# A change to a kernel

A Trainium2 kernel in Tile. Each change is traced through the code before it is run; then its result is given, and at the end why.

## The inputs

From the reference program:

~~~python
D_MODEL = 2048
BATCH = 1
SEQ = 256
DEPTH = 2
N_MIXERS = 2
NORM_EPS = 1e-6
SSD_EXPAND = 2
SSD_D_INNER = SSD_EXPAND * D_MODEL
SSD_HEAD_DIM = 64
SSD_N_HEADS = SSD_D_INNER // SSD_HEAD_DIM
SSD_N_GROUPS = 8
SSD_HEADS_PER_GROUP = SSD_N_HEADS // SSD_N_GROUPS
SSD_D_STATE = 128
SSD_CONV_WIDTH = 4
SSD_CHUNK = 128
SSD_CONV_DIM = SSD_D_INNER + 2 * SSD_N_GROUPS * SSD_D_STATE
SSD_IN_DIM = SSD_D_INNER + SSD_CONV_DIM + SSD_N_HEADS
DA_N_HEADS = 16
DA_HEAD_DIM = D_MODEL // DA_N_HEADS // 2
DA_V_DIM = 2 * DA_HEAD_DIM
Q_BLOCK = 128
D_FF = -(-8 * D_MODEL // (3 * 256)) * 256
kernel_name = "hybrid_ssd_diffattn_sandwich"
_drawn_inputs = setup_inputs
def setup_inputs(seed: int = 0) -> dict:
    key = jax.random.key(seed)
    ks = jax.random.split(key, 24)
    n_ssd = (DEPTH + 1) // 2
    n_att = DEPTH // 2
    f32 = jnp.float32
    def nrm(k, shape, scale):
        return jax.random.normal(k, shape, f32) * scale
    def gain(k, shape):
        return 1.0 + 0.02 * jax.random.normal(k, shape, f32)
    dt = jnp.exp(jax.random.uniform(ks[12], (n_ssd, SSD_N_HEADS), f32)
                 * (math.log(0.1) - math.log(0.001)) + math.log(0.001))
    return {
        "x": jax.random.normal(ks[0], (BATCH, SEQ, D_MODEL), f32),
        "norm_mix_pre": gain(ks[1], (DEPTH, D_MODEL)),
        "norm_mix_post": gain(ks[2], (DEPTH, D_MODEL)),
        "norm_ffn_pre": gain(ks[3], (DEPTH, D_MODEL)),
        "norm_ffn_post": gain(ks[4], (DEPTH, D_MODEL)),
        "ffn_w_gate": nrm(ks[5], (DEPTH, D_MODEL, D_FF), D_MODEL ** -0.5),
        "ffn_w_up": nrm(ks[6], (DEPTH, D_MODEL, D_FF), D_MODEL ** -0.5),
        "ffn_w_down": nrm(ks[7], (DEPTH, D_FF, D_MODEL), D_FF ** -0.5),
        "ssd_w_in": nrm(ks[8], (n_ssd, D_MODEL, SSD_IN_DIM), D_MODEL ** -0.5),
        "ssd_conv_w": nrm(ks[9], (n_ssd, SSD_CONV_WIDTH, SSD_CONV_DIM), SSD_CONV_WIDTH ** -0.5),
        "ssd_conv_b": nrm(ks[10], (n_ssd, SSD_CONV_DIM), 0.02),
        "ssd_dt_bias": dt + jnp.log(-jnp.expm1(-dt)),
        "ssd_a_log": jnp.log(jax.random.uniform(ks[11], (n_ssd, SSD_N_HEADS), f32, 1.0, 16.0)),
        "ssd_d": gain(ks[13], (n_ssd, SSD_N_HEADS)),
        "ssd_norm": gain(ks[14], (n_ssd, SSD_D_INNER)),
        "ssd_w_out": nrm(ks[15], (n_ssd, SSD_D_INNER, D_MODEL), SSD_D_INNER ** -0.5),
        "da_w_qkv": nrm(ks[16], (n_att, D_MODEL, 3 * D_MODEL), D_MODEL ** -0.5),
        "da_lambda_q1": nrm(ks[17], (n_att, DA_HEAD_DIM), 0.1),
        "da_lambda_k1": nrm(ks[18], (n_att, DA_HEAD_DIM), 0.1),
        "da_lambda_q2": nrm(ks[19], (n_att, DA_HEAD_DIM), 0.1),
        "da_lambda_k2": nrm(ks[20], (n_att, DA_HEAD_DIM), 0.1),
        "da_subln": gain(ks[21], (n_att, DA_V_DIM)),
        "da_w_out": nrm(ks[22], (n_att, D_MODEL, D_MODEL), D_MODEL ** -0.5),
    }
def setup_inputs(seed=0):
    import zlib
    import numpy as np
    out = dict(_drawn_inputs(seed))
    spreads = {}
    factors = {'norm_ffn_post': 3.293,
     'ssd_d': 10.078,
     'da_lambda_k1': 11.421,
     'da_lambda_q2': 4.13,
     'da_lambda_k2': 6.134,
     'da_subln': 40.672}
    for name, (base, spread) in spreads.items():
        noise = np.random.default_rng([zlib.crc32(name.encode()), seed]).standard_normal(out[name].shape)
        drawn = base * np.exp(spread * noise) if base else spread * noise
        out[name] = __import__('jax').numpy.asarray(drawn.astype(out[name].dtype))
    for name, factor in factors.items():
        out[name] = (out[name] * factor).astype(out[name].dtype)
    return out
~~~

## The kernel

This version passes the check below. Parts that the changes do not touch are left out, as marked.

~~~python
import math
from collections import deque
from contextlib import ExitStack
import concourse.bass as bass
import concourse.tile as tile
from concourse import mybir
from concourse._compat import with_exitstack
from concourse.masks import make_causal_mask, make_identity, make_upper_triangular
F32 = mybir.dt.float32
F32R = mybir.dt.float32r
AF = mybir.ActivationFunctionType
ALU = mybir.AluOpType
AX = mybir.AxisListType
P = 128
S = 256
NT = 2
D = 2048
KD = D // P
DI = 4096
NH = 64
FF = 5632
NFC = FF // 512
EPS = 1e-6
LAMBDA_INIT = 0.8 - 0.6 * math.exp(-0.3)
NEG = -1e30
WARM = 15
LAG = 4
LAG2 = 2
SEVEN = (2, 4, 6)
SEVEN_G = (2, 3, 4, 6)
SEVEN_F = (3, 2, 4, 6)
PARTS = [((10, 0, 1), (20, 0, 21, 1, 2, 3), {0: (21, 2), 2: (0, 21, 2)}),
# ... lines 33 to 35 left out
def trunk_kernel(ctx, tc, x_rows, x_cols, vec_cols, vec64, post_rows, lam_rows,
# ... lines 37 to 39 left out
    PSUM = bass.MemoryType.PSUM
    const = ctx.enter_context(tc.tile_pool(name="const", bufs=1))
    small = ctx.enter_context(tc.tile_pool(name="small", bufs=2))
    gapp = ctx.enter_context(tc.tile_pool(name="gapp", bufs=1))
    gap1 = gapp.tile([P, 8], F32, name="gap1")
    nc.gpsimd.memset(gap1, 0.0)
    mpool = ctx.enter_context(tc.tile_pool(name="mpool", bufs=2))
    actp = ctx.enter_context(tc.tile_pool(name="actp", bufs=8))
    rawp = ctx.enter_context(tc.tile_pool(name="rawp", bufs=3))
    ssd_ctx = ExitStack()
    hlA = ssd_ctx.enter_context(tc.tile_pool(name="hlA", bufs=4))
    accp = ctx.enter_context(tc.tile_pool(name="accp", bufs=4, space=PSUM))
    auxp = ctx.enter_context(tc.tile_pool(name="auxp", bufs=4, space=PSUM))
    dramp = ctx.enter_context(tc.tile_pool(name="dramp", bufs=1, space=bass.MemoryType.DRAM))
    def aux(name):
        return auxp.tile([P, 512], F32, tag="aux", name=name)
    ident = const.tile([P, P], F32, name="ident")
    make_identity(nc, ident)
    cols = const.tile([P, vec_cols.shape[1]], F32, name="cols")
    nc.scalar.dma_start(cols, vec_cols)
    o = 0
    def take(n):
        nonlocal o
        o += n
        return cols[:, o - n:o]
# ... lines 65 to 70 left out
    mhalf = const.tile([P, 1], F32, name="mhalf")
    nc.vector.memset(mhalf, -0.5)
    table = const.tile([P, 1], F32, name="table")
    nc.scalar.activation(table, mhalf, AF.Exp)
    def rstd_of(ss, n, name, eps=EPS):
        w = ss.shape[1]
        ms = small.tile([P, w], F32, tag=f"ms{w}", name=f"ms_{name}", bufs=4)
        nc.vector.tensor_scalar(ms, ss, 1.0 / n, eps, op0=ALU.mult, op1=ALU.add)
        r = small.tile([P, w], F32, tag=f"rs{w}", name=f"rs_{name}", bufs=6)
        e = mhalf if w == 1 else mhalf.to_broadcast([P, w])
        nc.gpsimd.tensor_tensor(r, ms, e, op=ALU.pow)
        return r
    gap0 = const.tile([P, 88], F32, name="gap0")
    nc.gpsimd.memset(gap0, 0.0)
    xT = [const.tile([P, 4, 2, S], F32R, name=f"xT{n}") for n in range(4)]
    xT_hi, xT_lo = [x[:, :, 0] for x in xT], [x[:, :, 1] for x in xT]
    def x_stat(kt, t):
        sl = slice(t * P, (t + 1) * P)
        return xT_hi[kt // 4][:, kt % 4, sl], xT_lo[kt // 4][:, kt % 4, sl]
# ... lines 90 to 93 left out
    def raw_tile():
        deep[1] += 1
        if deep[0] and deep[1] % 5 in (1, 3):
            return mpool.tile([P, 4, 512], F32, tag="m", name="rawm")
        return rawp.tile([P, 4, 512], F32, tag="raw", name="raw")
    def load(src):
        raw = rawp.tile([P, 4, 512], F32, tag="raw", name="raw")
        nc.sync.dma_start(raw, src)
        return raw
    fine = [1]
    def prep(raw, scale=None):
# ... lines 105 to 107 left out
        hi = hl[0].tile([P, w, 512], F32R, tag="hi", name=f"hi{i}")
        lo = hl[0].tile([P, w, 512], F32R, tag="lo", name=f"lo{i}")
# ... lines 110 to 121 left out
    def halves(src, scale=None, raw=None):
        raw = load(src) if raw is None else raw
        w = hl[1]
        for e in range(0, 4, w):
            hi, lo = prep(raw[:, e:e + w], scale and scale[e:e + w])
            for k in range(0, w, 2):
                yield hi[:, k:k + 2], lo[:, k:k + 2]
    deferred = []
    step_no = [0]
    def later(k, fn):
        at = step_no[0] + k
        i = len(deferred)
        while i and deferred[i - 1][0] > at:
            i -= 1
        deferred.insert(i, (at, fn))
    def tick():
        step_no[0] += 1
        while deferred and deferred[0][0] <= step_no[0]:
            deferred.pop(0)[1]()
    def lookup(dct, key):
        while key not in dct:
            deferred.pop(0)[1]()
        return dct[key]
    def flush(keep=0):
        while len(pending) > keep:
            pending.popleft()()
    def mv(blocks, stat, evac, lag, scale=None, loaded=(), cut=False):
        acc = {}
        last = 2 * len(blocks) - 1
        def run(i, t, hi, lo):
            if i == 0:
                acc[t] = accp.tile([P, 512], F32, tag="acc", name="acc")
            end = cut and i == last and t == 1
            if end:
                evac(t, acc[t])
            for cs in (slice(0, 256), slice(256, 512)) if end else (slice(0, 512),):
                if end:
                    acc[t] = accp.tile([P, 512], F32, tag="acc", name="acc")
                for j in range(2):
                    xh, xl = stat(i, j, t)
                    for q, (a, b) in enumerate(((xh, hi), (xh, lo), (xl, hi))):
                        nc.tensor.matmul(acc[t][:, cs], a, b[:, j, cs],
                                         start=((i == 0 or end) and j == 0 and q == 0),
                                         stop=(i == last - (cut and t == 1 and not end) and j == 1 and q == 2))
                if end:
                    evac(t, acc[t], cs)
            if i == last and not end:
                evac(t, acc[t])
        for b, src in enumerate(blocks):
            raw = loaded[b] if b < len(loaded) else None
            sc = scale(2 * b) + scale(2 * b + 1) if scale else None
            for i, (hi, lo) in enumerate(halves(src, sc, raw), 2 * b):
                run(i, 0, hi, lo)
                pending.append(lambda i=i, hi=hi, lo=lo: run(i, 1, hi, lo))
                flush(lag)
                tick()
    def mvs(jobs, order, stat, lag):
        acc = {}
        def run(job, i, t, hi, lo):
            blocks, evac = jobs[job]
            last = 2 * len(blocks) - 1
            if i == 0:
                acc[job, t] = accp.tile([P, 512], F32, tag="acc", name="acc")
            for j in range(2):
                xh, xl = stat(i, j, t)
                for q, (a, b) in enumerate(((xh, hi), (xh, lo), (xl, hi))):
                    nc.tensor.matmul(acc[job, t], a, b[:, j], start=(i == 0 and j == 0 and q == 0),
                                     stop=(i == last and j == 1 and q == 2))
            if i == last:
                evac(t, acc[job, t])
        for job, b in order:
            for i, (hi, lo) in enumerate(halves(jobs[job][0][b]), 2 * b):
                run(job, i, 0, hi, lo)
                pending.append(lambda job=job, i=i, hi=hi, lo=lo: run(job, i, 1, hi, lo))
                flush(lag)
                tick()
    def ws(blocks, evac):
        flush()
        acc = [accp.tile([P, 512], F32, tag="acc", name="acc") for _ in range(4)]
        last = 2 * len(blocks) - 1
        for i, (hi, lo) in enumerate(h for src in blocks for h in halves(src)):
            for ct in range(4):
                cs = slice(ct * P, (ct + 1) * P)
                for j in range(2):
                    kt = i * 2 + j
                    x = xT[kt // 4][:, kt % 4]
                    nc.tensor.matmul(acc[ct], hi[:, j, cs], x.rearrange("p a s -> p (a s)"),
                                     start=(i == 0 and j == 0), stop=False)
                    nc.tensor.matmul(acc[ct][:, :S], lo[:, j, cs], x[:, 0], start=False,
                                     stop=(i == last and j == 1))
                if i == last:
                    evac(ct, acc[ct][:, :S], acc[ct][:, S:])
            tick()
    def pair(blocks, stat, seven, form, done):
        flush()
        acc = {}
        end = len(blocks) - 1
        def mm(k, st, hi, lo, last):
            first = k not in acc
            if first:
                acc[k] = (auxp.tile([P, 512], F32, tag="aux", name="cp") if isinstance(k, str) else
                          accp.tile([P, 512], F32, tag="acc", name="acc"))
            for q, (a, b) in enumerate(((st[0], hi), (st[0], lo), (st[1], hi))):
                nc.tensor.matmul(acc[k], a, b, start=first and q == 0, stop=last and q == 2)
        ss = {}
        for kp, src in enumerate(blocks):
# ... lines 228 to 232 left out
            if kp not in seven:
                hi, lo = prep(raw)
                for t in range(NT):
                    for c, e in ((0, 2), (1, 0)):
                        for j in range(2):
                            mm((t, c), stat(kp, j, t), hi[:, e + j], lo[:, e + j], kp == end and j == 1)
                        if kp == end:
                            done(t, c, acc[(t, c)], ss)
                    tick()
                continue
            last = kp == seven[-1]
            hi, lo = prep(raw[:, 1:4])
            sh = hl[0].tile([P, 4, 512], F32R, tag="hi", name=f"sh{seq[0]}")
            sl = hl[0].tile([P, 4, 512], F32R, tag="lo", name=f"sl{seq[0]}")
            nc.vector.tensor_tensor(raw[:, 2], raw[:, 2], raw[:, 0], op=ALU.add)
            nc.scalar.copy(sh[:, 0], raw[:, 0])
            nc.scalar.copy(sh[:, 2], raw[:, 2])
            nc.vector.tensor_tensor(raw[:, 1], raw[:, 2], raw[:, 1], op=ALU.subtract)
            nc.scalar.copy(sh[:, 1], raw[:, 1])
            nc.vector.tensor_tensor(raw[:, 3], raw[:, 3], raw[:, 2], op=ALU.add)
            nc.scalar.copy(sh[:, 3], raw[:, 3])
            nc.vector.tensor_tensor(sl[:, 0:3], raw[:, 0:3], sh[:, 0:3].bitcast(F32), op=ALU.subtract)
            nc.vector.tensor_tensor(sl[:, 3], raw[:, 3], sh[:, 3].bitcast(F32), op=ALU.subtract)
            mm("p1", stat(kp, 0, 0), hi[:, 1], lo[:, 1], last)
            mm((0, 0), stat(kp, 1, 0), hi[:, 2], lo[:, 2], False)
            mm((0, 1), form(kp, 3), hi[:, 0], lo[:, 0], False)
            tick()
            mm("p6", form(kp, 2), sh[:, 2], sl[:, 2], last)
            mm("p5", form(kp, 1), sh[:, 1], sl[:, 1], last)
            mm("p7", form(kp, 0), sh[:, 0], sl[:, 0], last)
            mm((1, 0), stat(kp, 1, 1), sh[:, 3], sl[:, 3], False)
            tick()
            if last:
                s1, u, w, x = (t512(n) for n in ("s1", "su", "sw", "sx"))
                nc.scalar.copy(s1, acc["p1"])
                nc.vector.tensor_tensor(u, acc["p6"], s1, op=ALU.subtract)
                nc.vector.tensor_tensor(w, acc["p5"], u, op=ALU.add)
                nc.vector.tensor_tensor(u, acc["p7"], u, op=ALU.add)
                nc.vector.tensor_tensor(x, acc["p7"], w, op=ALU.add)
                ss.update({(0, 0): (s1, ALU.add), (0, 1): (w, ALU.add), (1, 0): (u, ALU.subtract), (1, 1): (x, ALU.add)})
    def split(dst_hi, dst_lo, src):
        nc.scalar.copy(dst_hi, src)
        nc.vector.tensor_tensor(dst_lo, src, dst_hi.bitcast(F32), op=ALU.subtract)
    def act_piece(src, name, scale=None):
        pt = aux(f"pt_{name}").rearrange("p (a b) -> p a b", a=4)
        for j in range(4):
            nc.tensor.transpose(pt[:, j], src[:, j * P:(j + 1) * P], ident)
        hi = actp.tile([P, 4, P], F32R, tag="acth", name=f"ah_{name}")
        lo = actp.tile([P, 4, P], F32R, tag="actl", name=f"al_{name}")
        if scale is None:
            split(hi, lo, pt)
        else:
            nc.scalar.activation(hi, pt, AF.Copy, scale=scale)
            nc.vector.scalar_tensor_tensor(lo, pt, scale, hi.bitcast(F32), op0=ALU.mult, op1=ALU.subtract)
        return hi, lo
    def row_sumsq(dst, src, junk):
        nc.scalar.activation(junk, src, AF.Square, accum_out=dst)
    def make_rstd_bc(dst, rs, diag):
        dgs = [diag() for _ in range(NT)]
        for t in range(NT):
            nc.gpsimd.tensor_scalar(dgs[t], ident, rs[t], None, op0=ALU.mult)
        def spread():
            pb = aux("pb")
            for t in range(NT):
                nc.tensor.matmul(pb[:, t * P:(t + 1) * P], ones, dgs[t], start=True, stop=True)
            nc.vector.tensor_copy(dst, pb[:, :S])
        return spread
    ones = const.tile([P, P], F32, name="ones")
    nc.gpsimd.memset(ones, 1.0)
    rstd_bc = const.tile([P, S], F32, name="rstd_bc")
    s4 = ssd_ctx.enter_context(tc.tile_pool(name="s4", bufs=5))
    s2 = ssd_ctx.enter_context(tc.tile_pool(name="s2", bufs=8))
    s1 = ssd_ctx.enter_context(tc.tile_pool(name="s1", bufs=2))
    pw_ = aux("pwarm")
    for _ in range(WARM):
        nc.tensor.matmul(pw_[:, :P], ones, ones, start=True, stop=True)
    z0_raw, xcs, xc_tiles = [], [], []
    for k2 in range(KD // 2):
        if k2 % 4 == 0:
            xc4 = mpool.tile([P, 4, 2, S], F32, tag="m", name="xc")
            xc_tiles.append(xc4)
        xcs.append(xc4[:, k2 % 4])
        nc.sync.dma_start(xcs[k2], x_cols[:, 2 * k2:2 * k2 + 2])
        if k2 < 6:
            if k2 % 2 == 0:
                z0_raw.append(rawp.tile([P, 4, 512], F32, tag="raw", name="raw"))
            ks = slice(k2 % 2 * 2, k2 % 2 * 2 + 2)
            nc.sync.dma_start(z0_raw[-1][:, ks], w_zxbc[0, k2 // 2][:, ks])
    x_made = set()
    def x_first(kt):
        if kt in x_made:
            return
        x_made.add(kt)
        xc = xcs[kt // 2][:, kt % 2]
        sc = pre_cols[0][:, kt:kt + 1]
        h = xT_hi[kt // 4][:, kt % 4]
        nc.scalar.activation(h, xc, AF.Copy, scale=sc)
        nc.vector.scalar_tensor_tensor(xT_lo[kt // 4][:, kt % 4], xc, sc, h.bitcast(F32),
                                       op0=ALU.mult, op1=ALU.subtract)
    def x_first_stat(i, j, t):
        x_first(2 * i + j)
        return x_stat(2 * i + j, t)
    dts = {}
    def dt_load():
        dts["raw"] = rawp.tile([P, KD, NH], F32, tag="raw", name="dtraw")
        nc.sync.dma_start(dts["raw"], w_dt)
    def dt_split():
        dts["w"] = []
        for e in range(2):
            w = hlA.tile([P, KD // 2, 2 * NH], F32R, tag=("hi", "lo")[e], name=f"dtw{e}")
            split(w[:, :, :NH], w[:, :, NH:], dts["raw"][:, e * KD // 2:(e + 1) * KD // 2])
            dts["w"].append(w)
    def dt_product():
        pdt = dts["p"] = accp.tile([P, 512], F32, tag="acc", name="pdt")
        for kt in range(KD):
            nc.tensor.matmul(pdt, dts["w"][kt // 8][:, kt % 8], xT[kt // 4][:, kt % 4].rearrange("p a s -> p (a s)"),
                             start=kt == 0, stop=kt == KD - 1)
    rs0, rh0 = [], []
    def squares(e):
        q = xc_tiles[e].rearrange("p a e s -> p (a e s)")
        for k in (0, 1024):
            nc.scalar.activation(q[:, k:k + 1024], q[:, k:k + 1024], AF.Square)
        for w in (1024, 512):
            nc.vector.tensor_tensor(q[:, :w], q[:, :w], q[:, w:2 * w], op=ALU.add)
        return q
    def row_stats():
        for kt in range(KD):
            x_first(kt)
        qa, qb = sq[0], squares(1)
        nc.vector.tensor_tensor(qa[:, :512], qa[:, :512], qb[:, :512], op=ALU.add)
        nc.vector.tensor_tensor(qa[:, :S], qa[:, :S], qa[:, S:2 * S], op=ALU.add)
        pss = aux("pss")
        for t in range(NT):
            nc.tensor.matmul(pss[:, t:t + 1], qa[:, t * P:(t + 1) * P], ones[:, :1], start=True, stop=True)
        for t in range(NT):
            rs0.append(rstd_of(pss[:, t:t + 1], D, f"in{t}"))
            r = const.tile([P, 1], F32, name=f"rh0_{t}")
            nc.vector.tensor_scalar(r, rs0[t], 0.5, None, op0=ALU.mult)
            rh0.append(r)
    sq = []
    cwh = s1.tile([P, 48, 4], F32, tag="cwh", name="cwh", bufs=1)
    cbh = s1.tile([P, 48], F32, tag="cbh", name="cbh", bufs=1)
    def halve():
        nc.vector.tensor_scalar(cwh, conv_w, 0.5, None, op0=ALU.mult)
        nc.vector.tensor_scalar(cbh, conv_b, 0.5, None, op0=ALU.mult)
    tri = s1.tile([P, P], F32, tag="tri", name="tri", bufs=1)
    make_upper_triangular(nc, tri, 1.0, diag=True)
    v64 = s1.tile([NH, 2], F32, tag="v64", name="v64", bufs=1)
    nc.scalar.dma_start(v64, vec64)
    def ht(tag, name):
        return s1.tile([NH, S], F32, tag=tag, name=name, bufs=1)
    dt_tok = s1.tile([P, 2, NH], F32, tag="dt_tok", name="dt_tok", bufs=1)
    ac_tok = s1.tile([P, 2, NH], F32, tag="ac_tok", name="ac_tok", bufs=1)
    ex_tok = s1.tile([P, 2, NH], F32, tag="ex_tok", name="ex_tok", bufs=1)
    acum_d = dramp.tile([NH, S], F32, name="acum_d")
    dtr, ta, tb, tcx = ht("dtr", "dtr"), ht("ta", "ta"), ht("tb", "tb"), ht("tc", "tcx")
    def dt_chain():
        p = dts["p"]
        nc.scalar.copy(ta, p[NH:, :S])
        nc.scalar.copy(dtr, p[:NH, S:])
        nc.vector.tensor_tensor(dtr, dtr, p[:NH, :S], op=ALU.add)
        nc.vector.tensor_tensor(dtr, dtr, ta, op=ALU.add)
        nc.vector.tensor_tensor(dtr, dtr, rstd_bc[:NH], op=ALU.mult)
        nc.vector.tensor_scalar(dtr, dtr, v64[:, 0:1], None, op0=ALU.add)
        nc.vector.scalar_tensor_tensor(ta, dtr, -1.0, dtr, op0=ALU.mult, op1=ALU.max)
        nc.scalar.activation(ta, ta, AF.Exp, scale=-1.0)
        nc.vector.tensor_scalar(tb, ta, 2.0, None, op0=ALU.add)
        nc.vector.reciprocal(tb, tb)
        nc.vector.tensor_tensor(ta, ta, tb, op=ALU.mult)
        nc.vector.tensor_tensor(tb, ta, ta, op=ALU.mult)
        nc.vector.tensor_scalar(tcx, tb, 1.0 / 17, 1.0 / 15, op0=ALU.mult, op1=ALU.add)
        for k in (13, 11, 9, 7, 5, 3, 1):
            nc.vector.tensor_tensor(tcx, tcx, tb, op=ALU.mult)
            nc.vector.tensor_scalar(tcx, tcx, 1.0 / k, None, op0=ALU.add)
        nc.vector.tensor_tensor(tcx, tcx, ta, op=ALU.mult)
        nc.vector.tensor_scalar(dtr, dtr, 0.0, None, op0=ALU.max)
        nc.vector.scalar_tensor_tensor(dtr, tcx, 2.0, dtr, op0=ALU.mult, op1=ALU.add)
        aexp = s1.tile([NH, 1], F32, tag="aexp", name="aexp", bufs=1)
        nc.scalar.activation(aexp, v64[:, 1:2], AF.Exp)
        nc.vector.tensor_scalar(ta, dtr, aexp, -1.0, op0=ALU.mult, op1=ALU.mult)
        onesh = s1.tile([NH, P], F32, tag="onesh", name="onesh", bufs=1)
        nc.gpsimd.memset(onesh, 1.0)
        for c in range(2):
            cs = slice(c * P, (c + 1) * P)
            nc.vector.tensor_tensor_scan(tb[:, cs], onesh, ta[:, cs], 0.0, op0=ALU.mult, op1=ALU.add)
        nc.scalar.activation(tcx[:, :P], tb[:, :P], AF.Exp, scale=-1.0, bias=tb[:, P - 1:P])
        nc.scalar.activation(tcx[:, P:], tb[:, P:], AF.Exp)
        nc.sync.dma_start(acum_d, tb)
    def dt_token():
        pq = aux("pdt_tok")
        for k, (src, dst) in enumerate(((dtr, dt_tok), (tb, ac_tok), (tcx, ex_tok))):
            for c in range(2):
                sl = slice((k * 2 + c) * NH, (k * 2 + c + 1) * NH)
                nc.tensor.transpose(pq[:, sl], src[:, c * P:(c + 1) * P], ident[:NH, :NH])
        for k, dst in enumerate((dt_tok, ac_tok, ex_tok)):
            nc.vector.tensor_copy(dst, pq[:, k * 2 * NH:(k + 1) * 2 * NH].rearrange("p (c h) -> p c h", c=2))
    def conv_silu(ps, ch, dst):
        v = s1.tile([P, S], F32, tag="v", name="v", bufs=2)
        nc.scalar.activation(v, ps, AF.Identity, scale=cwh[:, ch, 3:4], bias=cbh[:, ch:ch + 1])
        for k in range(3):
            nc.vector.scalar_tensor_tensor(v[:, 3 - k:], ps[:, :S - 3 + k], cwh[:, ch, k:k + 1], v[:, 3 - k:],
                                           op0=ALU.mult, op1=ALU.add)
        th = s1.tile([P, S], F32, tag="th", name="th", bufs=2)
        nc.scalar.activation(th, v, AF.Tanh)
        nc.vector.scalar_tensor_tensor(dst, th, 1.0, v, op0=ALU.add, op1=ALU.mult)
    def conv_chunk(blocks, ch0, dst, then=None):
        xs, lows = {}, {}
        def conv():
            for ct in range(4):
                x = xs[ct]
                nc.vector.tensor_tensor(x, x, lows[ct], op=ALU.add)
                nc.vector.tensor_tensor(x, x, rstd_bc, op=ALU.mult)
                conv_silu(x, ch0 + ct, x)
        def evac(ct, ps, pl):
            if ct % 2 == 0:
                tk = s1.tile([P, 2, S], F32, tag="tk", name="tk")
                lows.update({ct + e: tk[:, e] for e in range(2)})
            xs[ct] = dst(ct)
            nc.scalar.copy(xs[ct], ps)
            nc.scalar.copy(lows[ct], pl)
            if ct == 3:
                later(1, conv)
                if then:
                    then()
        ws(blocks, evac)
    bT, cT = {}, {}
    def bc_chunk(which, half):
        def dst(ct):
            g = half * 4 + ct
            d = (bT, cT)[which][g] = s1.tile([P, S], F32, tag="bc", name="bc", bufs=8)
            return d
        conv_chunk([w_zxbc[16 + 2 * which + half, k] for k in range(4)], 32 + 8 * which + 4 * half, dst)
    ssd_act = {}
    def decay_load(g, c):
        mt = s4.tile([P, 8, P], F32, tag="s4", name="mt")
        nc.sync.dma_start(mt, acum_d[g * 8:g * 8 + 8, c * P:(c + 1) * P].partition_broadcast(P))
        return mt
    def decay(g, c, mt, cbm):
        for h in range(8):
            nc.scalar.activation(mt[:, h], mt[:, h], AF.Relu, scale=-1.0,
                                 bias=ac_tok[:, c, g * 8 + h:g * 8 + h + 1])
        nc.scalar.activation(mt, mt, AF.Exp, scale=-1.0)
        nc.vector.tensor_tensor(mt, mt, cbm[:, c].unsqueeze(1).to_broadcast([P, 8, P]), op=ALU.mult)
    def products_cb(g, st):
        pcb = aux("pcb")[:, :3 * P].rearrange("p (k q) -> p k q", k=3)
        nc.tensor.matmul(pcb[:, 0:2], bT[g][:, :P], cT[g], start=True, stop=True)
        nc.tensor.matmul(pcb[:, 2], bT[g][:, P:], cT[g][:, P:], start=True, stop=True)
        st["cbm"] = s1.tile([P, 2, P], F32, tag="cbm", name="cbm", bufs=1)
        nc.vector.tensor_tensor(st["cbm"], pcb[:, 0:3:2], tri.unsqueeze(1).to_broadcast([P, 2, P]), op=ALU.mult)
        st["cb"] = s1.tile([P, P], F32, tag="dg", name="cbx")
        nc.scalar.copy(st["cb"], pcb[:, 1])
    zs, ys, gated = {}, {}, {}
    def z_chunk(g, stat=lambda i, j, t: x_stat(2 * i + j, t), loaded=()):
        def z_evac(t, ps):
            z = zs[(t, g)] = s2.tile([P, 512], F32, tag="zs", name="zs", bufs=2)
            th = s2.tile([P, 512], F32, tag="t2", name="zth")
            nc.scalar.activation(th, ps, AF.Tanh, scale=rh0[t])
            nc.vector.scalar_tensor_tensor(z, th, 1.0, ps, op0=ALU.add, op1=ALU.mult)
            gate_group(g, t)
        mv([w_zxbc[g, k] for k in range(4)], stat, z_evac, 1, loaded=loaded)
    def x_chunk(g):
        st, mts = {}, {}
        def dst(ct):
            if ct == 0:
                st["x"] = s4.tile([P, 4, S], F32, tag="s4", name="xg")
            return st["x"][:, ct]
        later(4, lambda: mts.update({c: decay_load(g, c) for c in range(2)}))
        later(6, lambda: products_cb(g, st))
        for c in range(2):
            later(6 + c, lambda c=c: decay(g, c, mts[c], st["cbm"]))
        conv_chunk([w_zxbc[8 + g, k] for k in range(4)], g * 4, dst, lambda: scan_group(g, st, mts))
    def scan_group(g, st, mts):
        h8 = slice(g * 8, g * 8 + 8)
        xd = {}
        def tokens(c):
            xg = st["x"]
            px = aux("px")
            for j in range(4):
                nc.tensor.transpose(px[:, j * P:(j + 1) * P], xg[:, j, c * P:(c + 1) * P], ident)
            px3 = px.rearrange("p (h d) -> p h d", h=8)
            xdt = xd[c] = s2.tile([P, 8, 64], F32, tag="t2", name="xdt")
            nc.vector.tensor_tensor(xdt, px3, dt_tok[:, c, h8].unsqueeze(2).to_broadcast([P, 8, 64]), op=ALU.mult)
        def exb(c):
            return ex_tok[:, c, h8].unsqueeze(2).to_broadcast([P, 8, 64])
        def diag(c):
            py = st[("py", c)] = aux("py").rearrange("p (a l) -> p a l", a=4)
            for a in range(4):
                for e in range(2):
                    nc.tensor.matmul(py[e * 64:(e + 1) * 64, a], xd[c][:, 2 * a + e], mts[c][:, 2 * a + e],
                                     start=True, stop=True)
        def skip(c):
            xg, py = st["x"], st[("py", c)]
            yT = st[("yT", c)] = s2.tile([P, 4, P], F32, tag="t2", name="yT")
            for a in range(4):
                nc.vector.scalar_tensor_tensor(yT[:, a], xg[:, a, c * P:(c + 1) * P], dsk[:, g * 4 + a:g * 4 + a + 1],
                                               py[:, a], op0=ALU.mult, op1=ALU.add)
        def turn(c):
            pt = aux("pyt")
            for a in range(4):
                nc.tensor.transpose(pt[:, a * P:(a + 1) * P], st[("yT", c)][:, a], ident)
            y = s2.tile([P, 8, 64], F32, tag="t2", name="y")
            pt3 = pt.rearrange("p (h d) -> p h d", h=8)
            if c == 0:
                nc.scalar.copy(y, pt3)
            else:
                nc.vector.tensor_tensor(y, st["o"], pt3, op=ALU.add)
            ys[(c, g)] = y
            gate_group(g, c)
        def carry():
            nc.gpsimd.tensor_tensor(xd[0], xd[0], exb(0), op=ALU.mult)
        def off():
            pyo = aux("pyo")
            nc.tensor.matmul(pyo, st["cb"], xd[0].rearrange("p h d -> p (h d)"), start=True, stop=True)
            yo = st["o"] = s2.tile([P, 8, 64], F32, tag="t2", name="yo")
            nc.vector.tensor_tensor(yo, pyo.rearrange("p (h d) -> p h d", h=8), exb(1), op=ALU.mult)
        later(6, lambda: (tokens(0), tokens(1)))
        later(7, lambda: (diag(0), diag(1), skip(0), carry()))
        later(8, lambda: skip(1))
        later(10, lambda: (off(), turn(0), turn(1)))
    def gate_group(g, t):
        if (t, g) not in zs or (t, g) not in ys:
# ... lines 554 to 557 left out
        ss = small.tile([P, 1], F32, tag="ss1", name="ssg", bufs=3)
# ... lines 559 to 562 left out
        if t == NT - 1:
            later(5, lambda: ssd_act.update({(u, g): act_piece(gated[(u, g)], f"s{g}_{u}") for u in range(NT)}))
    m = {}
    def m_tile(t):
        mt = mpool.tile([P, 4, 512], F32, tag="m", name="m")
        for n in range(4):
            m[(t, n)] = mt[:, n]
        return mt
    xres, xr_of = {}, {}
    rstd = {}
    def norm_chain(t, ss4, last_mw, step, final, t512):
        rn = rstd_of(ss4[:, 3:4], D, f"post{step}_{t}", ss4[:, 0:1])
        for n in range(4):
# ... lines 576 to 582 left out
            if final:
                continue
            pt = aux("ptx")
            for j in range(4):
                nc.tensor.transpose(pt[:, j * P:(j + 1) * P], xt[:, j * P:(j + 1) * P], ident)
# ... lines 588 to 594 left out
        def stats():
            st = small.tile([P, 4], F32, tag="ss4", name="ss_x", bufs=3)
            for n in range(4):
                row_sumsq(st[:, n:n + 1], xres[(t, n)], t512("junk"))
            s1_ = small.tile([P, 1], F32, tag="ss1", name="ssx", bufs=3)
            nc.vector.tensor_reduce(s1_, st, axis=AX.X, op=ALU.add)
            rstd[(step, t)] = rstd_of(s1_, D, f"pre{step}_{t}")
        if not final:
            later(5, stats)
    def out_proj(w, first, last, acts, kgs, step, final, lag, t512, pw, scale=None, ns=range(4), two={}, forms=None, md=None, mid=None,
                 weave=False):
        def sums(t, n):
            mt = m[(t, n)]
            row_sumsq(ss4[t][:, n:n + 1], mt, t512("junk"))
            dst = t512("mw") if n == 3 else mt
            (nc.vector if n == 3 else nc.gpsimd).tensor_tensor(dst, mt, pw(n), op=ALU.mult)
            return dst
        up = sorted(kgs)
        def stat(kg, j, t):
            hi, lo = lookup(acts, (t, kg // 2))
            return hi[:, kg % 2 * 2 + j], lo[:, kg % 2 * 2 + j]
        def up_stat(i, j, t):
            return stat(up[i], j, t)
        def row(t, e):
            if t not in ss4:
                ss4[t] = small.tile([P, 4], F32, tag="ss4", name="ss_m", bufs=3)
            if e not in summed[t]:
                summed[t].add(e)
                return sums(t, e)
        ss4 = {}
        summed = {t: set() for t in range(NT)}
        if last:
            pw(0)
            if two:
                pw(1)
        for n, seven in two.items():
            def done(t, c, ps, ss, n=n):
                y, op = ss[(t, c)]
                k = (t, n + 1 - c)
                nc.vector.tensor_tensor(y, ps, y, op=op)
                dst = None if last else md[t][:, (n + 1 - c) * 512:(n + 2 - c) * 512]
                if last:
                    nc.vector.tensor_tensor(m[k], m[k], y, op=ALU.add)
                elif first:
                    nc.sync.dma_start(dst, y)
                else:
                    nc.gpsimd.dma_start(dst, y, accum_op=ALU.add)
            pair([[w[n + e, kg // 2][:, kg % 2 * 2:kg % 2 * 2 + 2] for e in range(2)] for kg in kgs],
                 lambda i, j, t: stat(kgs[i], j, t), [kgs.index(kg) for kg in seven], lambda i, f: form_of(lookup(forms, kgs[i]), f), done)
            if last:
                for e in (0, 1):
                    later(4 + e, lambda e=n + e: [row(t, e) for t in range(NT)])
        if mid:
            mid()
        woven = []
        for n in ns:
            if last:
                if n == 2 and 0 not in ns:
                    later(6, lambda: pw(2))
                else:
                    pw(n)
            def halfway(t, ps, cs):
                mt = m[(t, 3)]
                nc.vector.tensor_tensor(mt[:, cs], mt[:, cs], ps[:, cs], op=ALU.add)
                if cs.start == 0:
                    last_mw.append(t512("mw"))
                    sa = small.tile([P, 1], F32, tag="ss1", name="ssh", bufs=3)
                else:
                    sa = ss4[t][:, 3:4]
                row_sumsq(sa, mt[:, cs], t512("junk")[:, cs])
                if cs.start == 0:
                    nc.vector.scalar_tensor_tensor(ss4[t][:, 0:1], sa, 1.0 / D, ss4[t][:, 0:1], op0=ALU.mult, op1=ALU.add)
                nc.vector.tensor_tensor(last_mw[0][:, cs], mt[:, cs], pw(3)[:, cs], op=ALU.mult)
                if cs.start:
                    norm_chain(t, ss4[t], last_mw[0], step, final, t512)
            last_mw = []
            def evac(t, ps, cs=None, n=n):
                if cs is not None:
                    return halfway(t, ps, cs)
                if final and n == 3 and t == 1:
                    nc.vector.tensor_tensor(m[(t, n)], m[(t, n)], ps, op=ALU.add)
                    return
                if first:
                    if n == 0:
                        m_tile(t)
                    nc.scalar.copy(m[(t, n)], ps)
                else:
                    nc.vector.tensor_tensor(m[(t, n)], m[(t, n)], ps, op=ALU.add)
                if not last:
                    return
                for e in range(n):
                    row(t, e)
                dst = row(t, n)
                if n == 2:
                    p3 = small.tile([P, 1], F32, tag="ss1", name="p3", bufs=3)
                    nc.vector.tensor_reduce(p3, ss4[t][:, 0:3], axis=AX.X, op=ALU.add)
                    nc.vector.tensor_scalar(ss4[t][:, 0:1], p3, 1.0 / D, EPS, op0=ALU.mult, op1=ALU.add)
                if n == 3:
                    norm_chain(t, ss4[t], dst, step, final, t512)
            if weave and n < 2:
                woven.append(([w[n, kg // 2] for kg in up[::2]], evac))
                if n:
                    mvs(woven, [(0, 0), (0, 1), (0, 2), (1, 0), (1, 1), (1, 2), (0, 3), (1, 3)], up_stat, lag)
                continue
            mv([w[n, kg // 2] for kg in up[::2]], up_stat, evac, LAG if last and n == 3 else lag,
               (lambda i: [scale[:, 2 * up[i] + j:2 * up[i] + j + 1] for j in range(2)]) if scale is not None else None,
               cut=final and n == 3)
    for half in range(2):
        if half == 0:
            later(2, dt_load)
            later(5, dt_split)
            later(6, lambda: sq.append(squares(0)))
            later(7, halve)
            later(7, row_stats)
            later(8, dt_product)
            later(8, lambda: later(1, make_rstd_bc(rstd_bc, rs0, lambda: s1.tile([P, P], F32, tag="dg", name="dg"))))
            later(10, dt_chain)
            later(15, dt_token)
            z_chunk(0, x_first_stat, z0_raw)
        bc_chunk(0, half)
        bc_chunk(1, half)
        for g in range(half * 4, half * 4 + 4, 2):
            x_chunk(g)
            x_chunk(g + 1)
            if g > 0:
                z_chunk(g)
            z_chunk(g + 1)
        if half == 0:
            out_proj(w_so, True, False, ssd_act, list(range(8)), 0, False, 1, None, None, ssd_norm)
    out_proj(w_so, False, False, ssd_act, list(range(8, 16)), 0, False, 1, None, None, ssd_norm, ns=range(0, 1))
    flush()
    ssd_ctx.close()
    postp = ctx.enter_context(tc.tile_pool(name="postp", bufs=1))
    t5 = ctx.enter_context(tc.tile_pool(name="t5", bufs=8))
    hlB = ctx.enter_context(tc.tile_pool(name="hlB", bufs=4))
    def t512(name, shape=(P, 512)):
        return t5.tile(list(shape), F32, tag="t512", name=name)
    def load_post(ix):
        def get(n):
            if n not in w:
                w[n] = t512("wpost") if n % 2 else postp.tile([P, 512], F32, tag="post", name="wpost")
                nc.sync.dma_start(w[n], post_rows[ix, n * 512:(n + 1) * 512].partition_broadcast(P))
            return w[n]
        w = {}
        return get
    def xr_tile(name, shape=(P, 2, 512), dtype=F32):
        return postp.tile(list(shape), dtype, tag="xr", name=name, bufs=4)
    def make_form(dct, key, sums, t512, keep=None):
        xf = t512("xf", (P, 2, NT, P))
        f = t512("f", (P, 4, P))
        sums(key, xf)
        b = xf.rearrange("p j t q -> p (j t) q")
        nc.vector.tensor_tensor(f[:, 0:2], xf[:, 0, 1:2].to_broadcast([P, 2, P]), b[:, 0:4:3], op=ALU.subtract)
        nc.vector.tensor_tensor(f[:, 2], xf[:, 0, 0], f[:, 1], op=ALU.subtract)
        nc.vector.tensor_tensor(f[:, 3], xf[:, 1, 0], f[:, 2], op=ALU.subtract)
        ff = dct[key] = xr_tile("ff", (P, 4, 2, P), F32R)
        split(ff[:, :, 0], ff[:, :, 1], f)
        if keep:
            nc.sync.dma_start(keep, ff.rearrange("p f h q -> p (f h q)").bitcast(F32))
    def form_of(ff, f):
        return ff[:, f, 0], ff[:, f, 1]
    def fetch_x(src):
        for t in range(NT):
            for h in range(2):
                xt = xr_tile("x")
                nc.sync.dma_start(xt, src(t, h))
                xr_of[(t, h)] = xt
                for e in range(2):
                    xres[(t, 2 * h + e)] = xt[:, e]
    fetch_x(lambda t, h: x_rows[t, :, h * 1024:(h + 1) * 1024].rearrange("p (e k) -> p e k", e=2))
    hl[:] = [hlB, 4]
    out_proj(w_so, False, True, ssd_act, list(range(8, 16)), 0, False, LAG2, t512, load_post(0), ssd_norm, ns=range(1, 4))
    def u_stat(i, j, t):
        return x_stat(2 * i + j, t)
    xr_d = [[dramp.tile([P, 1024], F32, name=f"xr_d{t}{h}") for h in range(2)] for t in range(NT)]
    def ffn(wg, wu, wd, step, final):
        acts, gt, forms, keep, dforms = {}, {}, {}, {}, {}
        def rs(t):
            return lookup(rstd, (step - 1, t))
        def g_evac(t, ps):
            gt[(t, 10)] = t512("g")
            nc.scalar.activation(gt[(t, 10)], ps, AF.Silu, scale=rs(t))
        def u_evac(t, ps):
            g = gt[(t, 10)]
            nc.vector.scalar_tensor_tensor(g, ps, rs(t), g, op0=ALU.mult, op1=ALU.mult)
            acts[(t, 10)] = act_piece(g, f"f{step}_10_{t}")
        def kp_stat(kp, j, t):
            return x_stat(2 * kp + j, t)
        def kg_stat(kg, j, t):
            hi, lo = lookup(acts, (t, kg // 2))
            return hi[:, kg % 2 * 2 + j], lo[:, kg % 2 * 2 + j]
        def kp_sums(kp, xf):
            x = xT[kp // 2][:, kp % 2 * 2:kp % 2 * 2 + 2].bitcast(F32)
            nc.vector.tensor_tensor(xf.rearrange("p j t q -> p j (t q)"), x[:, :, 0], x[:, :, 1], op=ALU.add)
        def kg_sums(kg, xf):
            for t in range(NT):
                hi, lo = (a[:, kg % 2 * 2:kg % 2 * 2 + 2].bitcast(F32) for a in lookup(acts, (t, kg // 2)))
                nc.vector.tensor_tensor(xf[:, :, t], hi, lo, op=ALU.add)
        def form(kp, f):
            return form_of(lookup(forms, kp), f)
        def g_done(p):
            def done(t, c, ps, ss):
                g, op = ss[(t, c)]
                gt[(t, 2 * p + 1 - c)] = g
                nc.vector.tensor_tensor(g, ps, g, op=op)
                nc.scalar.activation(g, g, AF.Silu, scale=rs(t))
            return done
        def u_done(p):
            def done(t, c, ps, ss):
                ch = 2 * p + 1 - c
                g = gt[(t, ch)]
                y, op = ss[(t, c)]
                nc.vector.tensor_tensor(y, ps, y, op=op)
                nc.vector.scalar_tensor_tensor(g, y, rs(t), g, op0=ALU.mult, op1=ALU.mult)
                def piece():
                    acts[(t, ch)] = act_piece(g, f"f{step}_{ch}_{t}")
                later(3, piece)
            return done
        def twos(w, c):
            return [[w[c + e, kp // 2, :, kp % 2 * 2:kp % 2 * 2 + 2] for e in range(2)] for kp in range(8)]
# ... lines 815 to 819 left out
        for k, kp in enumerate(SEVEN_F):
            keep[kp] = dramp.tile([P, 8 * P], F32, name=f"form{step}_{kp}")
            later(1 + 3 * k, lambda kp=kp: make_form(forms, kp, kp_sums, t512, keep[kp]))
        mv([wu[10, k] for k in range(4)], u_stat, u_evac, LAG2)
        def form_later(k, kg):
            later(k, lambda: make_form(dforms, kg, kg_sums, t512))
        md = [dramp.tile([P, D], F32, name=f"md{step}_{t}") for t in range(NT)]
        deep[0] = True
        for pi, (part, kgs, two) in enumerate(PARTS):
            if pi:
                def reload(kp):
                    forms[kp] = xr_tile("ff", (P, 4, 2, P), F32R)
                    nc.gpsimd.dma_start(forms[kp].rearrange("p f h q -> p (f h q)"), keep[kp])
                forms.clear()
                for k, kp in zip((0, 0, 1, 5), SEVEN_F):
                    if k:
                        later(k, lambda kp=kp: reload(kp))
                    else:
                        reload(kp)
# ... lines 839 to 854 left out
            else:
                deep[0] = False
                later(4, lambda: [nc.sync.dma_start(m_tile(t).rearrange("p n c -> p (n c)"), md[t])
                                  for t in range(NT)])
                out_proj(wd, False, True, acts, kgs, step, final, LAG2, t512, load_post(step), ns=range(2, 4),
                         two=two, forms=dforms,
                         mid=lambda: fetch_x(lambda t, h: xr_d[t][h].rearrange("p (e k) -> p e k", e=2)))
    ffn(w_g0, w_u0, w_d0, 1, False)
    causal = t512("causal", (P, P))
    make_causal_mask(nc, causal, NEG)
    lsum = const.tile([P, 2], F32, name="lsum")
    neglam = const.tile([P, 1], F32, name="neglam")
    def lam():
        lamv = t512("lamv", (P, 4, 64))
        nc.scalar.dma_start(lamv, lam_rows.partition_broadcast(P))
        for e in range(2):
            nc.vector.tensor_tensor(lamv[:, 2 * e], lamv[:, 2 * e], lamv[:, 2 * e + 1], op=ALU.mult)
            nc.vector.tensor_reduce(lsum[:, e:e + 1], lamv[:, 2 * e], axis=AX.X, op=ALU.add)
        nc.scalar.activation(lsum, lsum, AF.Exp)
        nc.vector.tensor_tensor(neglam, lsum[:, 1:2], lsum[:, 0:1], op=ALU.subtract)
        nc.vector.tensor_scalar(neglam, neglam, -LAMBDA_INIT, None, op0=ALU.add)
    later(14, lam)
    subc = const.tile([P, 1], F32, name="subc")
# ... lines 878 to 880 left out
    def attention_group(hg):
        v = {}
        def v_evac(t, ps):
            if t == 0:
                vt = mpool.tile([P, 4, 512], F32, tag="m", name="v")
                v.update({e: vt[:, e] for e in range(NT)})
            nc.scalar.activation(v[t], ps, AF.Copy, scale=lookup(rstd, (1, t)))
        mv([w_qkv[8 + hg, k] for k in range(4)], u_stat, v_evac, LAG2 if hg else LAG)
        flush()
        if hg == 0:
            make_rstd_bc(rstd_bc, [lookup(rstd, (1, t)) for t in range(NT)], lambda: t512("dg", (P, P)))()
            for t in range(NT):
                qsc.append(const.tile([P, 1], F32, name=f"qsc{t}"))
                nc.vector.tensor_scalar(qsc[t], rstd[(1, t)], 0.125, None, op0=ALU.mult)
        qk = {}
        def qk_evac(which, ct, ps, pl):
            if ct % 2 == 0:
                qk[(which, ct // 2)] = actp.tile([P, 2, S], F32, tag=("acth", "actl")[which], name="qk")
            dst = qk[(which, ct // 2)][:, ct % 2]
            nc.scalar.copy(dst, pl)
            nc.vector.tensor_tensor(dst, dst, ps, op=ALU.add)
            if which:
                nc.vector.tensor_tensor(dst, dst, rstd_bc, op=ALU.mult)
        for which in range(2):
            ws([w_qkv[4 * which + hg, k] for k in range(4)],
               lambda ct, ps, pl, which=which: qk_evac(which, ct, ps, pl))
        prT, es, eps_s = {}, {}, {}
        def scores(t, hps):
            nk, ts, nh = t + 1, slice(t * P, (t + 1) * P), 2 * len(hps)
            banks = [aux(f"sc{c}") if t else accp.tile([P, 512], F32, tag="acc", name=f"sc{c}") for c in range(2)]
            sc = [b[:, :nh * nk * P].rearrange("p (h k) -> p h k", h=nh) for b in banks]
            for h in range(nh):
                qT, kT = qk[(0, hps[h // 2])], qk[(1, hps[h // 2])]
                for c in range(2):
                    cp = slice(c * 64, (c + 1) * 64)
                    nc.tensor.matmul(sc[c][:, h], qT[cp, h % 2, ts], kT[cp, h % 2, :nk * P], start=True, stop=True)
            return t, hps, sc
        def softmax(t, hps, sc):
            nk, ts, nh = t + 1, slice(t * P, (t + 1) * P), 2 * len(hps)
            mx = small.tile([P, 2, 4], F32, tag="mx", name="mx", bufs=4)[:, :, :nh]
            sm = small.tile([P, 2, 4], F32, tag="sm", name="sm", bufs=4)[:, :, :nh]
# ... lines 922 to 931 left out
            rs = small.tile([P, 4], F32, tag="rsm", name="rsm", bufs=4)[:, :nh]
# ... lines 933 to 937 left out
            if t not in eps_s:
                eps_s[t] = small.tile([P, 4], F32, tag="eps", name="eps", bufs=4)
# ... lines 940 to 943 left out
        def turn(t, hps):
            nk, nh = t + 1, 2 * len(hps)
            pp = aux("pp").rearrange("p (h b q) -> p h b q", h=nh, b=nk)
            for h in range(nh):
                for kb in range(nk):
                    nc.tensor.transpose(pp[:, h, kb], es[(t, hps[h // 2])][:, h % 2, kb * P:(kb + 1) * P], ident)
            pr = t512("prT", (P, nh, nk, P))
            nc.scalar.copy(pr, pp)
            for k, hp in enumerate(hps):
                prT[(t, hp)] = pr[:, 2 * k:2 * k + 2]
        def weigh(t):
            po = aux("po")
            for hh in range(4):
                hs = slice(hh * P, (hh + 1) * P)
# ... lines 958 to 963 left out
            ss = small.tile([P, 4], F32, tag="sso", name="sso", bufs=2)
            nc.vector.tensor_reduce(ss, ob, axis=AX.X, op=ALU.add)
            nc.vector.scalar_tensor_tensor(ss, ss, 1.0 / P, eps_s[t], op0=ALU.mult, op1=ALU.add)
            ro = small.tile([P, 4], F32, tag="rs4", name="ro", bufs=6)
# ... lines 968 to 970 left out
        def piece(t):
            att[(t, hg)] = act_piece(es[t].rearrange("p h d -> p (h d)"), f"o{hg}_{t}", scale=subc)
        def all_scores():
            b = scores(1, (0,))
            a = scores(0, (0, 1))
            c = scores(1, (1,))
            for x in (a, b, c):
                softmax(*x)
        k = hg < 3
        later(2 + k, all_scores)
        later(9 + k, lambda: (turn(0, (0, 1)), turn(1, (0,)), turn(1, (1,))))
        later(10 + k, lambda: (weigh(0), weigh(1)))
        later(12 + k, lambda: (piece(0), piece(1)))
    for hg in range(4):
        attention_group(hg)
# ... lines 986 to 988 left out
def _pack(w):
    k, n = w.shape
    return w.reshape(k // 512, 4, P, n // 512, 512).transpose(3, 0, 2, 1, 4)
def _cols(v):
    v = v.reshape(v.shape[0] // P, P, -1).transpose(1, 0, 2)
    return v.reshape(P, -1)
# ... lines 995 to 1019 left out
def kernel(**inputs):
# ... lines 1021 to 1027 left out
    for name, v in _layout(_np, {k: _np.asarray(v) for k, v in inputs.items()}).items():
        v = _np.ascontiguousarray(v)
        arrays[f"in_{name}_dram"] = v
        args.append(nc.dram_tensor(f"in_{name}_dram", v.shape, _mybir.dt.from_np(v.dtype), kind="ExternalInput").ap())
    args.append(nc.dram_tensor("out_0_dram", (S, D), _mybir.dt.float32, kind="ExternalOutput").ap())
# ... lines 1033 to 1037 left out
~~~

## The check

Each version is built for the chip and then run in the instruction-level simulator with its race detector on. The run must end, and the outputs must be finite and agree with the reference within bounds. A version can fail by a data race, a semaphore race, a deadlock, NaN or inf, wrong values, a read of memory that it has not written, or a refusal by the build. The simulator fills memory that was never written with NaN and refuses most reads of bytes that still belong to an earlier tile. Tile gives a tile its slot at its first write; tiles of one tag take their slots in the order in which the code first writes them, while other ready work may be reordered; a deadlock over slots is found when the kernel is built.

## Change 1, to the kernel above

~~~diff
--- before.py
+++ after.py
@@ -343,7 +343,7 @@
             split(w[:, :, :NH], w[:, :, NH:], dts["raw"][:, e * KD // 2:(e + 1) * KD // 2])
             dts["w"].append(w)
     def dt_product():
-        pdt = dts["p"] = accp.tile([P, 512], F32, tag="acc", name="pdt")
+        pdt = dts["p"] = aux("pdt")
         for kt in range(KD):
             nc.tensor.matmul(pdt, dts["w"][kt // 8][:, kt % 8], xT[kt // 4][:, kt % 4].rearrange("p a s -> p (a s)"),
                              start=kt == 0, stop=kt == KD - 1)
@@ -358,6 +358,7 @@
     def row_stats():
         for kt in range(KD):
             x_first(kt)
+        dt_product()
         qa, qb = sq[0], squares(1)
         nc.vector.tensor_tensor(qa[:, :512], qa[:, :512], qb[:, :512], op=ALU.add)
         nc.vector.tensor_tensor(qa[:, :S], qa[:, :S], qa[:, S:2 * S], op=ALU.add)
@@ -706,7 +707,6 @@
             later(6, lambda: sq.append(squares(0)))
             later(7, halve)
             later(7, row_stats)
-            later(8, dt_product)
             later(8, lambda: later(1, make_rstd_bc(rstd_bc, rs0, lambda: s1.tile([P, P], F32, tag="dg", name="dg"))))
             later(10, dt_chain)
             later(15, dt_token)
~~~

### Trace

1. The hunks.
 - Hunk 1: `dts["p"]` moves from `accp` (tag "acc", 4 banks) to `aux("pdt")`, which is `auxp` (tag "aux", 4 banks), `[P, 512]` F32 as before.
 - Hunk 2: `dt_product()` is called inside `row_stats`, after the `x_first` loop and before `squares(1)`.
 - Hunk 3: `later(8, dt_product)` goes, so the product is emitted at step 7 instead of step 8.

2. Is the moved name defined, and does its data exist by step 7? `later` counts from `step_no[0]` = 0 in the half-0 block. `z_chunk(0)` runs `mv` over 4 blocks with 2 indices each, i = 0..7, and one `tick()` follows each i. The tick after i=0 makes step 1, and the tick after i=6 makes step 7. `dt_load` ran at 2 and `dt_split` at 5, so `dts["raw"]` and both entries of `dts["w"]` exist. `dt_product` is defined above `row_stats`. Step 7 pops `halve` first and then `row_stats`, each exactly once.

3. Are all xT slices written before the product reads them? The product reads `xT[kt // 4][:, kt % 4]` for kt = 0..15, high and low halves together. By i=6 `x_first_stat` has made kt 0..13 (2*6+1). The loop in `row_stats` makes 14 and 15 through `nc.scalar.activation(h, ...)` and `scalar_tensor_tensor(xT_lo...)`, and the call stands after that loop. Had it stood above the loop, kt 14 and 15 would have been unwritten at the read. The printed order closes it.

4. Are the weights written? `dtw0` covers kt 0..7 and `dtw1` kt 8..15, each `[P, 8, 128]`, with `w[:, :, :NH]` and `w[:, :, NH:]` both filled by `split`. The index `kt // 8`, `kt % 8` stays inside. The matmul has 128 output rows and 512 columns of fp32, exactly one 2 KiB bank; the Trainium skill's PSUM page sets that limit. Start is at kt=0 and stop at kt=15, in a bank of its own.

5. Does the aux rotation hold? First writes in code order: pwarm, pdt (step 7), pss (step 7), pb (step 9, from the `spread` that the step-8 lambda defers by 1). These fill four slots. `dt_chain` at step 10 reads `p[NH:, :S]`, `p[:NH, S:]` and `p[:NH, :S]`. No fifth aux tile is asked for before step 10. `pdt_tok` at step 15 reuses pwarm's slot, whose only accessors are the warm-up matmuls. The next aux tile, from `products_cb`, follows later and can take pdt's slot, already released by `dt_chain`'s copies and add.

6. Could a cycle form among pdt, pss and pb? `dt_chain` needs `rstd_bc`, which needs pb, which needs `rs0`, which needs pss. The copies and the add from pdt precede the multiply by `rstd_bc`, and pss and pb have free slots while pdt is held. `z_evac` at i=7 needs `rh0`, filled at step 7 behind the product on TensorE; the product waits on nothing from z's evacuation. No cycle.

7. What about the acc tag? z_chunk takes two banks, then `ws` asks for four. Before, pdt held one until `dt_chain`; now the four `ws` banks wait only for z's two evacuations. Those need `rh0`, from step 7, and a z output slot. Pressure drops. No remaining code expects pdt in `accp`; `dt_chain` finds it through `dts["p"]`.

8. Do the hi/lo slots of `hlA` still drain? `dtw0` takes a "hi" slot and `dtw1` a "lo" slot at step 5. Their last reader is now emitted one step sooner, before z's i=7 matmuls. Any later hi or lo tile that needs their slot is freed by an earlier instruction than before. How `prep` fills tiles is left out, but its position relative to this reader only becomes more favourable.

9. Does the new position break the in-place squares? `squares(1)` overwrites `xc_tiles[1]`, which the product never reads; it reads xT. `squares(0)` at step 6 overwrites kt 0..7 after their `x_first`. Both unchanged.

10. Bank conflicts: pdt, pss and pb lie in different aux slots, and Tile orders TensorE's writes against the later ScalarE and VectorE reads of pdt. `nc.scalar.copy(ta, p[NH:, :S])` reads PSUM with a legal engine, as does the VectorE add with one PSUM input (`dtr` is in SBUF). The total stays at 4 + 4 banks.

11. Weighing: no fault was found. The riskiest new access is the product's read of xT for kt 14 and 15 one step earlier, closed by `for kt in range(KD): x_first(kt)` directly above the call. The second is aux occupancy until step 10, closed by the four-slot count in step 5. The arithmetic is the same. The forecast is a pass.

Verdict before the run: it passes the check (chance of passing: 96 in 100).

### Result

The version passed the check. It also gave the right result on a Trainium2 chip.

## Why change 1 passed

A near version read memory that it had not written, or went out of bounds:

~~~text
RuntimeError: Attempt to read data for sbuf tensor xT3_102 (id: 15) accessed memory that's uninitialized
~~~

From that version to this one:

~~~diff
--- before.py
+++ after.py
@@ -359,4 +359,5 @@
         for kt in range(KD):
             x_first(kt)
+        dt_product()
         qa, qb = sq[0], squares(1)
         nc.vector.tensor_tensor(qa[:, :512], qa[:, :512], qb[:, :512], op=ALU.add)
@@ -706,5 +707,5 @@
             later(6, lambda: sq.append(squares(0)))
             later(7, halve)
-            later(7, lambda: (dt_product(), row_stats()))
+            later(7, row_stats)
             later(8, lambda: later(1, make_rstd_bc(rstd_bc, rs0, lambda: s1.tile([P, P], F32, tag="dg", name="dg"))))
             later(10, dt_chain)
~~~

The place where it could most easily break is `dt_product`'s read of `xT[kt // 4][:, kt % 4]` for all 16 values of kt. Now it is emitted at step 7. The tick that reaches step 7 follows i=6 of `z_chunk(0)`, where `x_first_stat` has made kt 0 to 13 only (2*6+1). What keeps it right is `for kt in range(KD): x_first(kt)` in `row_stats`: it writes kt 14 and 15, and `dt_product()` stands after it.

The near version's run shows what that order prevents. There `later(7, lambda: (dt_product(), row_stats()))` emits the product before the loop. Tile orders a read only behind writes already traced, and kt 14 and 15 lie in the fourth tile, `xT3`, which holds kt 12 to 15. The simulator reports exactly that tile: `sbuf tensor xT3_102 ... uninitialized`. The rule comes from the code order and the message. The original kernel was safe because `later(8, dt_product)` ran after both i=7 and `row_stats`.

The other risk, the move to `aux`, holds: pwarm, pdt, pss and pb are the four aux tiles before `dt_chain` at step 10 reads pdt.

The trace in hindsight. Step 3 decided it, and it also foretold the near version's fault: "Had it stood above the loop, kt 14 and 15 would have been unwritten". Recounted: 2*6+1 = 13 at step 7, so two slices remain for the loop. The aux count of step 5 also stands: four tiles before step 10, and `pdt_tok` at step 15 is the fifth. Step 8 rests partly on `prep`, which is left out, and says so. The result settles the slot doubts of steps 5 to 8 for the build, and the chip run gave the right result.

To carry over. When a consumer is moved to an earlier step among deferred calls, count which slices its producers have written by that step, and check that any call filling the rest is emitted before the read.
